# A change to a kernel

A Trainium2 kernel in raw Bass. Each change is traced through the code before it is run; then its result is given, and at the end why.

## The inputs

From the reference program:

~~~python
D_MODEL = 1024
BATCH = 1
SEQ = 512
DEPTH = 2
GRID_W = 64
CTX_LEN = 256
N_MIXERS = 2
GLA_HEADS = 4
GLA_DK = D_MODEL // 2
GLA_DV = D_MODEL
GLA_DK_HEAD = GLA_DK // GLA_HEADS
GLA_DV_HEAD = GLA_DV // GLA_HEADS
GLA_LOW_RANK = 16
GLA_GATE_NORM = 16.0
GLA_CHUNK = 64
ROPE_BASE = 10000.0
NA_HEADS = 16
NA_HEAD_DIM = D_MODEL // NA_HEADS
NA_KH = 8
NA_KW = 16
D_FF = 2816
CONV_W = 3
EPS = 1e-6
MLA_HEADS = 8
QK_NOPE_DIM = 64
QK_ROPE_DIM = 32
QK_HEAD_DIM = QK_NOPE_DIM + QK_ROPE_DIM
V_HEAD_DIM = 64
Q_LORA_RANK = 384
KV_LORA_RANK = 256
ROPE_THETA = 10000.0
Q_BLOCK = 128
RWKV_HEAD_DIM = 64
RWKV_HEADS = 4
RWKV_WIDTH = RWKV_HEADS * RWKV_HEAD_DIM
DECAY_LORA = 64
AAA_LORA = 64
GATE_LORA = 128
MV_LORA = 32
GN_EPS = 64e-5
CONV_WIDTH = 256
CONV_K = 3
D_FF_2 = 4 * D_MODEL
N_BRANCH = 3
NORM_EPS = 1e-6
GATE_COLS = N_BRANCH * D_MODEL
MLA_COLS = Q_LORA_RANK + KV_LORA_RANK + QK_ROPE_DIM
RWKV_COLS = 3 * RWKV_WIDTH + DECAY_LORA + AAA_LORA + GATE_LORA
def setup_inputs(seed=0):
    out = dict(first_inputs(seed))
    for name, value in second_inputs(seed + 1).items():
        if name != "x":
            out[name + "_2"] = value
    return out
def setup_inputs(seed=0):
    import zlib
    import numpy as np
    out = dict(_drawn_inputs(seed))
    spreads = {}
    factors = {'norm1_g': 4.235,
     'norm2_g': 4.04,
     'ffn_conv_b': 6.329,
     'gla_a_b': 3.822,
     'gla_norm_g': 7.955,
     'na_rpb': 8.0,
     'mla_q_a_norm_2': 8.0,
     'mla_kv_a_norm_2': 6.423,
     'mla_q_norm_2': 8.0,
     'mla_k_norm_2': 8.0,
     'rwkv_w2_2': 5.763,
     'rwkv_a0_2': 4.202,
     'rwkv_k_k_2': 2.858,
     'rwkv_k_a_2': 2.706,
     'rwkv_ln_w_2': 3.156,
     'rwkv_ln_b_2': 8.0,
     'rwkv_v_mu_2': 3.514,
     'rwkv_v0_2': 7.405}
    for name, (base, spread) in spreads.items():
        noise = np.random.default_rng([zlib.crc32(name.encode()), seed]).standard_normal(out[name].shape)
        drawn = base * np.exp(spread * noise) if base else spread * noise
        out[name] = __import__('jax').numpy.asarray(drawn.astype(out[name].dtype))
    for name, factor in factors.items():
        out[name] = (out[name] * factor).astype(out[name].dtype)
    return out
~~~

## The kernel

This version passes the check below. Parts that the changes do not touch are left out, as marked.

~~~python
import numpy as np
import concourse.bass as bass
import concourse.mybir as mybir
F32 = mybir.dt.float32
I32 = mybir.dt.int32
FR = mybir.dt.float32r
ALU = mybir.AluOpType
ACT = mybir.ActivationFunctionType
AX = mybir.AxisListType
D = 1024
TL, TC = 512, 256
TA = TL + TC
# ... lines 13 to 27 left out
    at, out = 0, {}
# ... lines 29 to 36 left out
    at, out = 0, {}
# ... lines 38 to 51 left out
    def at(self, *key):
        if not key or key[0] is None:
            return None, 0
        if not self.sem:
            return None, 0
        return self.sem[key[0]], self.count[key]
# ... lines 58 to 63 left out
    def then_inc(self, sem, by):
        return self
class Port:
# ... lines 67 to 69 left out
    def up(self, name, *key):
        by = 16 if self.name == "sp" else 1
        assert self.ev.maker.setdefault(name, self.name) == self.name, name
        n = self.n[name] = self.n.get(name, 0) + by
        if key or name not in self.ev.count:
            if self.ev.sem:
                assert n <= self.ev.count[(name,) + key], (name, key)
            else:
                self.ev.count[(name,) + key] = n
        if self.name != "sp":
            self.own = (name, n)
        return self.ev.sem.get(name), by
    def wait_ge(self, sem, n):
        if sem is None or n <= self.seen.get(sem.name, 0):
            return
        self.seen[sem.name] = n
        if self.eng is not None:
            self.eng.wait_ge(sem, n)
# ... lines 88 to 102 left out
    def f(self, o, i, func, bias=0.0, scale=1.0, total=None):
        self.behind()
        return self.eng.activation(o, i, func, bias=bias, scale=scale, accum_out=total) if self.eng else Nothing()
    def tt(self, o, a, b, op):
        self.behind()
        return self.eng.tensor_tensor(o, a, b, op) if self.eng else Nothing()
# ... lines 109 to 113 left out
    def stt(self, o, a, s, b, op0, op1):
        self.behind()
        return self.eng.scalar_tensor_tensor(out=o, in0=a, scalar=s, in1=b, op0=op0, op1=op1) if self.eng else Nothing()
# ... lines 117 to 119 left out
    def cp(self, o, i):
        self.behind()
        return self.eng.tensor_copy(o, i) if self.eng else Nothing()
# ... lines 123 to 154 left out
        before = []
# ... lines 156 to 160 left out
def program(nc, T, out, ctx):
    ev = Events()
    at = ev.at
# ... lines 164 to 178 left out
    NBt = ctx.enter_context(nc.sbuf_tensor("NBt", [128, 2 * TA + 2 * TL], F32))
# ... lines 180 to 192 left out
    NF = [one_pass("na_h", 0, 8 * TA), one_pass("na_l", 8 * TA + 4096, 8 * TA), one_pass("na_w", 8 * TA + 10240, 6144)]
# ... lines 194 to 196 left out
    X = Xt[:, :].rearrange("p (k t) -> p k t", k=8)
    H = Ht[:, :].rearrange("p (k t) -> p k t", k=8)
    ident, ones, bd64 = KC[:, 0:128], KC[:, 128:256], KC[:, 256:384]
    acc, rstd = NBt[:, 0:TA], NBt[:, TA:2 * TA]
    sqt = [NBt[:, 2 * TA + i * TL:2 * TA + i * TL + TL] for i in range(2)]
    MOD = [MODt[:, 96 * i:96 * i + 96].rearrange("p (n s) -> p n s", s=2) for i in range(2)]
    GN = [AT[:, 16 * j:16 * j + 16].rearrange("p (n s) -> p n s", s=2) for j in range(4)]
    XL = X[:, :, TC:TA]
    H2 = one_pass("h2_h", 4 * TL, 8 * TL)[:, :].rearrange("p (k t) -> p k t", k=8)
    vfirst = Ht[:, 2 * TL:4 * TL]
    LAT, CTX, LOW = (TC, TL), (0, TC), (0, TL)
    def like(x, o):
        return x if len(o.shape) == 2 else x.rearrange("p (a b) -> p a b", a=o.shape[1])
    def V(name, j=0, n=1):
        o, _ = VS[name]
        return SV[:, o + j:o + j + n]
# ... lines 213 to 223 left out
    def psum(*key):
        b, size = ev.bank.get(key, (0, 1))
        return PS[:, 512 * b:512 * (b + size)]
    def stream(sp, key, freed, parts):
        i = turn["slot"] % NSLOT
        turn["slot"] += 1
        before = turn["used"].get(i)
# ... lines 231 to 235 left out
        for W, k0, nk, c0, cw in parts:
            v = ring[:, o:o + nk * cw].rearrange("p (k c) -> p k c", k=nk)
            src = W[k0 * 128:(k0 + nk) * 128, c0:c0 + cw].rearrange("(k p) c -> p k c", p=128)
# ... lines 239 to 267 left out
        def act(self, act, upto):
            for j in range(self.made["act"], min(upto, len(self.specs))):
                W, k0, nk, c0, cw = self.specs[j]
                act.wait_ge(*loaded(self.name, j))
                if j >= self.n:
                    act.wait_ge(*at(*self.done(j - self.n)))
                act.f(self.view(j, 0), raw((self.name, j), nk * cw), ACT.Copy).then_inc(*act.up("w_hi", self.name, j))
                self.made["act"] = j + 1
        def dve(self, dve, upto):
            for j in range(self.made["dve"], min(upto, len(self.specs))):
                W, k0, nk, c0, cw = self.specs[j]
                dve.wait_ge(*at("w_hi", self.name, j))
                dve.tt(self.view(j, 1), raw((self.name, j), nk * cw), self.view(j, 0).bitcast(F32),
                       ALU.subtract).then_inc(*dve.up("w_lo", self.name, j))
                self.made["dve"] = j + 1
    def products(pe, ring_, split, j, nk, segs, src, ready, full, freed, half=None):
        wh, wl = split.tiles(j)
        nt = wh.shape[2] // 128
        o = {}
        for t in range(nt):
            for s in range(len(segs)):
                o[t, s], before = ring_.take(*freed(t, s))
                for x in before:
                    pe.wait_ge(*at(*x))
        pe.wait_ge(*at("w_lo", split.name, j))
        for k in range(nk):
            if half and 2 * k == nk:
                half()
            for t in range(nt):
                c = slice(128 * t, 128 * t + 128)
                for s, (t0, tn) in enumerate(segs):
                    hi, lo = src(k, t0, tn)
                    pe.wait_ge(*at(*ready(k, s)))
                    pe.mm(o[t, s][:, 0:tn], wh[:, k, c], hi, k == 0, False)
                    pe.mm(like(o[t, s][:, 0:tn], lo), wh[:, k, c], lo, False, False)
                    i = pe.mm(o[t, s][:, 0:tn], wl[:, k, c], hi, False, k == nk - 1)
                    if k == nk - 1:
                        i.then_inc(*pe.up("pr_full", *full(t, s)))
# ... lines 306 to 328 left out
    def rstd_pe(pe, rg, st, segs, names):
        for s, (t0, tn) in enumerate(segs):
            o, before = rg.take("rs_v", st, s, 0)
            emptied(pe, before)
            pe.wait_ge(*at("ones"))
            pe.wait_ge(*at(names[s], st, 7, s))
            sums_pe(pe, o, acc[:, t0:t0 + tn], tn // 128).then_inc(*pe.up("rs_full", st, s))
    def rows_pe(pe, rg, st, segs):
        for s, (t0, tn) in enumerate(segs):
            o, before = rg.take("nx", st, 7, s)
            emptied(pe, before)
            pe.wait_ge(*at("rs_v", st, s, 2))
            pe.mm(o[:, 0:tn], ones, rstd[:, t0:t0 + tn], True, True).then_inc(*pe.up("rs_full", st, s, "row"))
# ... lines 342 to 355 left out
    def rstd_of(st, s, tn):
        return psum("nx", st, 7, s)[:, 0:tn]
    def norm_dve(dve, st, segs, gain, shift, lo):
        late, z = [], 0
        def low():
            k, s, y = late.pop(0)
            hi_, lo_ = lo(k, *segs[s])
            y = like(y, lo_)
            hi_ = hi_ if len(hi_.shape) == len(lo_.shape) else like(hi_, lo_)
            dve.wait_ge(*at("nh", st, k, s))
            if shift is not None:
                dve.stt(lo_, y, shift(k, s), hi_.bitcast(F32), ALU.add, ALU.subtract).then_inc(*dve.up("nl", st, k, s))
            else:
                dve.tt(lo_, y, hi_.bitcast(F32), ALU.subtract).then_inc(*dve.up("nl", st, k, s))
        for k in range(8):
            for s, (t0, tn) in enumerate(segs):
                dve.wait_ge(*at("rs_full", st, s, "row"))
                y = sqt[z % 2][:, 0:tn]
                z += 1
                dve.stt(y, X[:, k, t0:t0 + tn], gain(k, s), rstd_of(st, s, tn), ALU.mult,
                        ALU.mult).then_inc(*dve.up("nx", st, k, s))
                if late:
                    low()
                late.append((k, s, y))
        while late:
            low()
    def norm_act(act, st, segs, shift, hi):
        z = 0
        for k in range(8):
            for s, (t0, tn) in enumerate(segs):
                act.wait_ge(*at("nx", st, k, s))
                o, y = hi(k, t0, tn)[0], sqt[z % 2][:, 0:tn]
                y = like(y, o)
                z += 1
                if shift is not None:
                    act.f(o, y, ACT.Identity, bias=shift(k, s)).then_inc(*act.up("nh", st, k, s))
                else:
                    act.f(o, y, ACT.Copy).then_inc(*act.up("nh", st, k, s))
# ... lines 394 to 454 left out
    O = ga(8 * TA).rearrange("p (k t) -> p k t", k=8)
# ... lines 456 to 500 left out
    def gla_turns(levels, chunks, bg, seen):
# ... lines 502 to 504 left out
        def ready(k):
# ... lines 506 to 553 left out
    def gla_sp(sp):
# ... lines 555 to 559 left out
        W = T["gla_w_in"][0]
# ... lines 561 to 573 left out
    def gla_pe(pe):
        rg = banks(range(8))
# ... lines 576 to 634 left out
        def ready(h):
# ... lines 636 to 663 left out
        def levels(k):
# ... lines 665 to 667 left out
            for l in range(LEV + 2):
# ... lines 669 to 681 left out
                if l >= 2:
# ... lines 683 to 686 left out
                    for x, o in enumerate(outs):
                        a = 128 * x
                        if j < 2:
                            hs = SUBS[j]
                            for b in range(0, 128, 2 * hs):
                                lo, hi = slice(b, b + hs), slice(b + hs, b + 2 * hs)
# ... lines 693 to 777 left out
    def gla_act(act):
# ... lines 779 to 792 left out
        def project(h):
            z = h % 2
            for q, scl in enumerate((128 ** -0.5, 1.0)):
                for s, (t0, tn) in enumerate((CTX, LAT)):
# ... lines 797 to 801 left out
                    act.f(QK[z][:, q, t0:t0 + tn], psum("gla_made", "g_in", h, q, s)[:, 0:tn], ACT.Copy,
                          scale=scl).then_inc(*act.up("gla_made", "g_in", h, q, s))
# ... lines 804 to 820 left out
        def gates(h):
# ... lines 822 to 828 left out
            for d in (1, 0):
# ... lines 830 to 838 left out
                act.f(EL[z][:, d, :], B2[z][:, d, :].rearrange("p (c s) -> p c s", s=CH)[:, :, lst], ACT.Exp,
                      scale=sgn).then_inc(*act.up("decay_exp", "el", h, d))
# ... lines 841 to 843 left out
        def ready(h):
# ... lines 845 to 915 left out
    def gla_dve(dve):
# ... lines 917 to 976 left out
        def ready(h):
# ... lines 978 to 1024 left out
        def chunks(k):
# ... lines 1026 to 1038 left out
            def outputs(x):
                c = 2 * seg + x
                cs = slice(c * CH, c * CH + CH)
                ov, src = O[:, 2 * h:2 * h + 2, cs], psum("o_f", k, x)[:, 0:256].rearrange("p (e t) -> p e t", e=2)
# ... lines 1043 to 1096 left out
    def gla_pool(pool):
# ... lines 1098 to 1117 left out
        def ready(h):
# ... lines 1119 to 1171 left out
        for what, f0, n, nk in ffn_groups(i):
# ... lines 1173 to 1201 left out
        if what in ("out", "down"):
# ... lines 1203 to 1206 left out
    def ffn_sp(sp, i):
        split = ffn_split(i)
        for j in range(len(split.specs)):
            split.load(sp, j)
    def ffn_pe(pe, i):
        st, segs, rg, split = f"f{i}", ffn_segs(i), banks(range(8)), ffn_split(i)
        for j, (what, f0, n, nk) in enumerate(ffn_groups(i)):
# ... lines 1214 to 1216 left out
            src, ready = {"out": (lambda k, t0, tn: mix_at(i, k, t0, tn), lambda k, s: ("mix_lo", i, k, s)),
# ... lines 1218 to 1224 left out
    def ffn_act(act, i):
        st, segs, split = f"f{i}", ffn_segs(i), ffn_split(i)
# ... lines 1227 to 1249 left out
        for j, (what, f0, n, nk) in enumerate(ffn_groups(i)):
# ... lines 1251 to 1254 left out
            for t in range(2):
                for s, (t0, tn) in enumerate(segs):
                    f = f0 + n + t
                    c = fac[f % 2][:, t0:t0 + tn]
                    if what == "gate":
# ... lines 1260 to 1262 left out
                        act.f(c, psum(*freed_by(i, j, what, f0, n)(t, s))[:, 0:tn], ACT.Identity, bias=V(f"conv_b{i}", f),
                              scale=V(f"conv_w{i}_1", f)).then_inc(*act.up("cc", st, f, s))
# ... lines 1265 to 1278 left out
    def ffn_dve(dve, i):
        st, segs, split = f"f{i}", ffn_segs(i), ffn_split(i)
        dve.after("gla" if i == 0 else "na")
        split.dve(dve, 1)
        for k in range(8):
            for s, (t0, tn) in enumerate(segs):
                hi, lo = mix_at(i, k, t0, tn)
                dve.wait_ge(*at("mix_hi", i, k, s))
                dve.tt(lo, o_at(i, k, t0, tn), hi.bitcast(F32), ALU.subtract).then_inc(*dve.up("mix_lo", i, k, s))
        for j, (what, f0, n, nk) in enumerate(ffn_groups(i)):
# ... lines 1289 to 1292 left out
            for t in range(2):
                for s, (t0, tn) in enumerate(segs):
# ... lines 1295 to 1302 left out
                    elif what == "value":
                        hi, lo = Gs(n + t, t0, tn)
# ... lines 1305 to 1308 left out
                    else:
                        k, x = n + t, X[:, n + t, t0:t0 + tn]
                        gate = MOD[i][:, (16 if what == "out" else 40) + k, f_col[s]:f_col[s] + 1]
# ... lines 1312 to 1319 left out
        for st2 in (st, "na" if i == 0 else "fin"):
# ... lines 1321 to 1360 left out
    def na_sp(sp):
        W = T["na_w_qkv"][0]
# ... lines 1363 to 1386 left out
        rg = banks(range(8))
# ... lines 1388 to 1554 left out
    def na_pool(pool):
        pool.after("f0")
        def split_pool(p, tl):
            o, n = (0, 2048) if p == "qk" else (4096, 1024)
            hi, lo = NF[2][:, o:o + n], NF[2][:, o + n:o + 2 * n]
            pool.wait_ge(*at("na_hi", p, tl))
            pool.tt(lo, raw(("na" + p, tl), n), hi.bitcast(F32), ALU.subtract).then_inc(*pool.up("na_lo", p, tl))
# ... lines 1562 to 1572 left out
    r_sum, q_sum = acc[:, TC:TA], rstd[:, TC:TA]
    def final_pe(pe):
        rg = banks(range(8))
        for j, (x, name) in enumerate(((r_sum, ("ss_p", "fin", 7, 0)), (q_sum, ("ssg", 7)))):
# ... lines 1577 to 1580 left out
        for j, x in enumerate((r_sum, q_sum)):
            o, before = rg.take(*(("fin_x", 7), ("nx", "h0", 7, 0))[j])
            emptied(pe, before)
            pe.wait_ge(*at("final", "fin_d", j))
            pe.mm(o, ones, x, True, True).then_inc(*pe.up("fin_full", j, "row"))
    def final_dve(dve):
# ... lines 1587 to 1591 left out
        dve.stt(q, sums_of(psum("final", "fin_v", 1), 4), 1 / 1024, r, ALU.mult, ALU.mult).then_inc(*dve.up("final", "fin_v", 1))
# ... lines 1593 to 1597 left out
        for j in range(2):
            dve.wait_ge(*at("fin_full", j, "row"))
        for k in range(9):
            if k < 8:
                x, y = X[:, k, TC:TA], sqt[k % 2]
                dve.stt(x, x, V("final_g", k), psum("fin_x", 7), ALU.mult, ALU.mult).then_inc(*dve.up("fin_x", k))
                dve.stt(y, x, V("attn_norm0", k), psum("nx", "h0", 7, 0), ALU.mult, ALU.mult).then_inc(*dve.up("nx", "h0", k, 0))
            if k:
                hi, lo = h2_at(k - 1)
                dve.wait_ge(*at("nh", "h0", k - 1, 0))
                dve.tt(lo, like(sqt[(k - 1) % 2], lo), like(hi.bitcast(F32), lo), ALU.subtract).then_inc(*dve.up("nl", "h0", k - 1, 0))
    def final_act(act):
        act.wait_ge(*at("final", "fin_v", 2))
        act.f(rs8, rs8, ACT.Sqrt).then_inc(*act.up("fin_r"))
        norm_act(act, "h0", (LAT,), None, h2_at)
# ... lines 1613 to 1616 left out
    def h2_made(l, k):
        return at("nl", ("h0", "a1")[l], k, 0)
    def halved(n, *key):
        o = ev.slot.get(key, 0) * SLOT
        return [ringr[:, o + p * 1024:o + p * 1024 + n].rearrange("p (k c) -> p k c", k=8) for p in (0, 1)]
    def halve_act(act, n, *key):
        o = ev.slot.get(key, 0) * SLOT + 1024
        act.wait_ge(*loaded(*key))
        act.f(ringr[:, o:o + n], raw(key, n), ACT.Copy).then_inc(*act.up("t_hi", *key))
    def halve_pool(pool, n, *key):
        o = ev.slot.get(key, 0) * SLOT
        pool.wait_ge(*at("t_hi", *key))
        pool.tt(ringr[:, o:o + n], raw(key, n), ringr[:, o + 1024:o + 1024 + n].bitcast(F32), ALU.subtract).then_inc(*pool.up("t_lo", *key))
    def tile_pe(pe, l, o, n, key, turns):
        wl, wh = halved(n, *key)
        pe.wait_ge(*at("t_lo", *key))
        for k in range(8):
            hi, lo = h2_at(k)
            pe.wait_ge(*h2_made(l, k))
            pe.mm(o, wh[:, k, :], hi, k == 0, False)
            pe.mm(like(o, lo), wh[:, k, :], lo, False, False)
            t = pe.mm(o, wl[:, k, :], hi, False, k == 7)
# ... lines 1639 to 1665 left out
    sa.at = a_at
# ... lines 1667 to 1708 left out
    def mla_sp(sp, l):
        W = T["w_in"][l]
# ... lines 1711 to 1731 left out
    def merge_sp(sp, l, gate, wb, nk, n):
        stream(sp, ("mg", l, gate, n), ("mg_full", l, gate, n), [(T["w_in"][l], 0, 8, gate * 1024 + n * 128, 128)])
        stream(sp, ("mw", l, gate, n), ("mo_full", l, gate, n), [(wb, 0, nk, n * 128, 128)])
    def merge_pe(pe, rg, l, gate, nk, src, ready):
        for n in range(8):
            o, before = rg.take("sg", l, gate, n)
            emptied(pe, before)
            for t in tile_pe(pe, l, o, 1024, ("mg", l, gate, n), True):
                if t is not None:
                    t.then_inc(*pe.up("mg_full", l, gate, n))
                yield
            wo, = slot(("mw", l, gate, n), (nk, 128))
            pe.wait_ge(*loaded("mw", l, gate, n))
            o, before = rg.take("mo", l, gate, n)
            emptied(pe, before)
            pe.wait_ge(*at(*ready))
            for k in range(nk):
                t = pe.mm(o, wo[:, k, :], src[:, k, :], k == 0, k == nk - 1)
            t.then_inc(*pe.up("mo_full", l, gate, n))
            yield
            yield
    def merge_act(act, l, gate):
        for n in range(8):
            if n < 7:
                halve_act(act, 1024, "mg", l, gate, n + 1)
            for _ in range(4):
                yield
            act.wait_ge(*at("mg_full", l, gate, n))
            if n:
                act.wait_ge(*at("mo", l, gate, n - 1))
            act.f(YB[:, 0, :], psum("sg", l, gate, n), ACT.Sigmoid).then_inc(*act.up("sg", l, gate, n))
            yield
            yield
    def merge_dve(dve, l, gate, first):
        for n in range(8):
            for _ in range(5):
                yield
            dve.wait_ge(*at("mo_full", l, gate, n))
            dve.wait_ge(*at("sg", l, gate, n))
            if n and not first:
                dve.wait_ge(*at("mg_p", l, n - 1))
            dve.tt(MG[n] if first else YB[:, 1, :], psum("mo", l, gate, n), YB[:, 0, :], ALU.mult).then_inc(*dve.up("mo", l, gate, n))
            yield
    def merge_pool(pool, l, gate, first):
        for n in range(8):
            if n < 7:
                halve_pool(pool, 1024, "mg", l, gate, n + 1)
            for _ in range(5):
                yield
            if not first:
                pool.wait_ge(*at("mo", l, gate, n))
                pool.tt(MG[n], MG[n], YB[:, 1, :], ALU.add).then_inc(*pool.up("mg_p", l, n))
            yield
    def mla_pe(pe, l):
        rg = banks(range(8))
# ... lines 1787 to 1792 left out
        for j, (k0, nk) in enumerate(M_CUT):
            wl, wh = m_in_parts(l, j)
            pe.wait_ge(*at("t_lo", "m_in", l, j))
            for k in range(k0, k0 + nk):
                pe.wait_ge(*h2_made(l, k))
                hi, lo = h2_at(k)
                for t in range(4):
                    h_ = hi[:, 128 * t:128 * t + 128]
                    l_ = lo[:, 128 * t:128 * t + 128] if k >= 4 else lo[:, t // 2, 128 * (t % 2):128 * (t % 2) + 128]
# ... lines 1802 to 1905 left out
    def m_in_parts(l, j):
        k0, nk = M_CUT[j]
        o = ev.slot.get(("m_in", l, j), 0) * SLOT
        return [z.rearrange("p (k c) -> p k c", k=nk) for z in (ringr[:, o:o + 672 * nk], M_hi[:, 672 * k0:672 * (k0 + nk)])]
    def mla_act(act, l):
# ... lines 1911 to 1916 left out
        else:
            rstd_act(act, "a1", (LAT,))
            norm_act(act, "a1", (LAT,), None, h2_at)
        halve_act(act, 1024, "cv", l, 0)
        act.after(prev_end(l))
        def front():
# ... lines 1923 to 1927 left out
            for t in range(4):
                act.wait_ge(*at("mla_in", "mi", l, t, 1))
                act.f(jq[:, 0:384], M1q[:, t, :], ACT.Square, scale=384 ** -0.5, total=ss8[:, t:t + 1]).then_inc(*act.up("mla_made", "m_sq"))
                act.f(jq[:, 384:640], M1k[:, t, 0:256], ACT.Square, scale=1 / 16, total=ss8[:, 4 + t:5 + t]).then_inc(*act.up("mla_made", "m_sq"))
                act.f(jq[:, 640:672], M1k[:, t, 256:288], ACT.Square, scale=96 ** -0.5, total=pe4[:, t:t + 1]).then_inc(*act.up("mla_made", "m_sq", l, t))
# ... lines 1933 to 1935 left out
            for c in range(5):
                act.wait_ge(*at("mla_in_full", "ct_full", l, c))
                act.f(cT[c], psum("mla_made", "ct", l, c), ACT.Identity, scale=V(f"q_a_norm{l}", c) if c < 3 else V(f"kv_a_norm{l}", c - 3)).then_inc(
                    *act.up("mla_made", "ct", l, c))
            yield 5
            for t in range(4):
# ... lines 1942 to 1944 left out
                act.f(jq.rearrange("p (b x) -> p b x", b=2), half_heads(psum("mla_in", "qn", l, t)), ACT.Square, scale=96 ** -0.5).then_inc(
                    *act.up("mla_made", "q_sq", l, t))
                act.wait_ge(*at("mla_in_full", "kv_full", l, t))
                kv = psum("mla_in", "kn", l, t).rearrange("p (h w e) -> p h w e", h=8, w=2)
                act.f(jk[:, 0:512].rearrange("p (h e) -> p h e", h=8), kv[:, :, 0, :], ACT.Square, scale=96 ** -0.5).then_inc(*act.up("mla_made", "k_sq", l, t))
# ... lines 1950 to 1953 left out
        def pair(p):
            for w in range(2):
                for hd in range(2):
# ... lines 1957 to 1959 left out
                    act.f(QKH[p % 2][w][0:96, hd, :], psum("mla_head", "qk", l, p, w, hd)[0:96, :], ACT.Identity,
                          scale=V(f"{'qk'[w]}_norm{l}")[0:96, :]).then_inc(*act.up("mla_head", "qk", l, p, w, hd))
                    yield
        def scores(it):
# ... lines 1964 to 1969 left out
            for hd in range(2):
                act.f(MP[z][:, hd, 0:n], o[:, 512 * hd:512 * hd + n], ACT.Exp, bias=mst[z][:, 2 + hd:3 + hd], scale=sc_,
# ... lines 1972 to 1986 left out
    def rope_tables(dve):
        a, k, r = rt_[0], rt_[1], rt_[2]
        dve.wait_ge(*at("ld_pos", 1))
        dve.cp(rt_[3][:, 0:4], pos4.bitcast(I32)).then_inc(*dve.up("rt"))
# ... lines 1991 to 1997 left out
        src = a
        for cc in (c1, c2, c3):
            dve.stt(r, k, -cc, src, ALU.mult, ALU.add).then_inc(*dve.up("rt"))
            src = r
# ... lines 2002 to 2007 left out
    def rope_gains(dve, l):
        dve.wait_ge(*at("mla_made", "rt_a", 1))
        for w in range(2):
            g = rgain[l][w]
            for half in range(2):
                a, b = slice(16 * half, 16 * half + 16), slice(16 - 16 * half, 32 - 16 * half)
                dve.tt(ropes[w][0][:, :, a], cosb, bc(g[:, a], 1, 4), ALU.mult).then_inc(*dve.up("rt"))
                dve.stt(ropes[w][1][:, :, a], sinb, 1.0 if half else -1.0, bc(g[:, b], 1, 4), ALU.mult, ALU.mult).then_inc(*dve.up("rt"))
    def swapped(x):
        return bass.AP(x.tensor, x.offset + 16, [list(d) for d in x.ap[:-1]] + [[-16, 2], [1, 16]])
    def mla_dve(dve, l):
# ... lines 2019 to 2021 left out
        def front():
            rope_gains(dve, l)
            for t in range(4):
                dve.wait_ge(*at("mla_in_full", "mi_full", l, t))
                dve.cp(M1q[:, t, :], psum("mla_in", "mi", l, t, 0)[:, 0:384]).then_inc(*dve.up("mla_in", "mi", l, t, 0))
                dve.cp(M1k[:, t, :], psum("mla_in", "mi", l, t, 1)[:, 0:288]).then_inc(*dve.up("mla_in", "mi", l, t, 1))
# ... lines 2028 to 2041 left out
            for t in range(4):
                dve.wait_ge(*at("mla_made", "q_sq", l, t))
# ... lines 2044 to 2082 left out
        def flip(it):
# ... lines 2084 to 2087 left out
            dve.cp(MPT[it % 2][:, :, 0:n], psum("m_pt", l, it).rearrange("p (h t) -> p h t", h=2)[:, :, 0:n]).then_inc(*dve.up("m_pt", l, it))
        def values(it):
            p, m = m_work[it]
            dve.wait_ge(*at("mo_att", l, it))
            dve.cp(OA[:, p, 128 * m:128 * m + 128], PS[:, 512 * 6 + 128 * m:512 * 6 + 128 * m + 128]).then_inc(*dve.up("m_oa", l, p, m))
        def side():
# ... lines 2094 to 2099 left out
            for n in range(2):
                dve.tt(CU[:, n, 2:514], CC[2 + n], CC[4 + n], ALU.mult).then_inc(*dve.up("conv", "yc"))
                dve.ts(YC[:, n, :], CU[:, n, 0:TL], V(f"cw{l}_0", n), None, ALU.mult, None).then_inc(*dve.up("conv", "yc"))
                for j in (1, 2):
                    dve.stt(YC[:, n, :], CU[:, n, j:j + TL], V(f"cw{l}_{j}", n), YC[:, n, :], ALU.mult, ALU.add).then_inc(*dve.up("conv", "yc"))
# ... lines 2105 to 2109 left out
    def mla_pool(pool, l):
        for j, (k0, nk) in enumerate(M_CUT):
            wl, wh = m_in_parts(l, j)
            pool.wait_ge(*at("t_hi", "m_in", l, j))
            pool.tt(wl, raw(("m_in", l, j), 672 * nk).rearrange("p (k c) -> p k c", k=nk), wh.bitcast(F32), ALU.subtract).then_inc(*pool.up("t_lo", "m_in", l, j))
# ... lines 2115 to 2136 left out
    ra.at = s_base + 8 * TL
# ... lines 2138 to 2169 left out
    M = C[:, 7, 0:128].rearrange("p (k v) -> p k v", k=2)
# ... lines 2171 to 2179 left out
    def rw_sp(sp, l):
        W = T["w_in"][l]
# ... lines 2182 to 2202 left out
    def rw_pe(pe, l):
        rg = banks(range(8))
# ... lines 2205 to 2212 left out
        def chain():
# ... lines 2214 to 2251 left out
            for j, src in enumerate((rv, a_, rk)):
                for n in range(2):
                    o, before = rg.take("rw_made", "tr_in", l, j, n)
                    emptied(pe, before)
                    for c in range(4):
                        t = pe.tr(o[:, c * 128:c * 128 + 128], src[:, n, c * 128:c * 128 + 128], ident)
# ... lines 2258 to 2388 left out
        rg = turn["rg8"] = banks(range(8))
# ... lines 2390 to 2399 left out
    def rw_act(act, l):
# ... lines 2401 to 2412 left out
        def chain():
# ... lines 2414 to 2417 left out
            for n in range(2):
                for j in range(3):
                    act.wait_ge(*at("rw_in_full", "wag_full", l, n, j))
                    o = psum("rw_made", "wag", l, n, j)
                    if j < 2:
                        act.f((s_, a_)[j][:, n, :], o, ACT.Sigmoid, bias=V(f"{('w0', 'a0')[j]}{l}", n)).then_inc(*act.up("rw_made", "wag", l, n, j))
# ... lines 2424 to 2426 left out
            if l:
                yield
                for n in range(2):
                    act.wait_ge(*at("rw_in_full", "vs_full", n))
                    act.f(kk[:, n, :], psum("rw_made", "vs", n), ACT.Sigmoid, bias=V("v0", n)).then_inc(*act.up("rw_made", "vs", n))
                    yield
            yield
            for n in range(2):
                act.wait_ge(*at("rw_in", "kk", l, n))
                act.f(rtm[0], kk[:, n, :], ACT.Square).then_inc(*act.up("rw_made", "kk_sq", l, n))
# ... lines 2437 to 2440 left out
            for n in range(2):
# ... lines 2442 to 2444 left out
                act.f(EC[:, n, :, 1:129], d4, ACT.Exp, scale=-KAP).then_inc(*act.up("rw_made", "ec"))
                act.f(EC[:, n, :, 0], lastc, ACT.Exp, scale=KAP / 2).then_inc(*act.up("rw_made", "ec"))
                act.f(EN[:, n, :], Dm[:, n, :], ACT.Exp, scale=KAP).then_inc(*act.up("rw_made", "ec"))
                act.f(wm[:, n, :], lastc, ACT.Exp, scale=-KAP / 2).then_inc(*act.up("rw_made", "ec", l, n))
# ... lines 2449 to 2494 left out
        for n in range(2):
            act.wait_ge(*at("rw_normed", "ym", l, n))
            act.f(rtm[n], yT[:, n, :], ACT.Square, scale=1 / 8).then_inc(*act.up("rw_made", "y_sq", l, n))
    def rw_dve(dve, l):
        dve.after(f"m{l}")
        dve.memset(C[:, :, 0:1], 0.0).then_inc(*dve.up("rw_in", "r_c0"))
        for n in range(8):
            dve.wait_ge(*at("rw_made", "r_c", l, n))
            dve.tt(dif[n % 2], C[:, n, 0:TL], C[:, n, 1:513], ALU.subtract).then_inc(*dve.up("rw_in", "r_mx"))
            dve.stt(mx[:, n, :], dif[n % 2], V(f"mu{l}", n), C[:, n, 1:513], ALU.mult, ALU.add).then_inc(*dve.up("rw_in", "r_mx", l, n))
        def chain():
# ... lines 2506 to 2508 left out
            if l == 0:
                dve.cp(vfirst[:, :].rearrange("p (k t) -> p k t", k=2), rv).then_inc(*dve.up("rw_in", "vf"))
            else:
                dve.memset(xv[0:32, 0:1], 0.0).then_inc(*dve.up("rw_in", "xvm_"))
                dve.wait_ge(*at("rw_made", "xv"))
                dve.tt(rtm[0][0:32, :], xv[0:32, 0:TL], xv[0:32, 1:513], ALU.subtract).then_inc(*dve.up("rw_in", "xvm_"))
                dve.stt(rtm[1][0:32, :], rtm[0][0:32, :], V("v_mu")[0:32, :], xv[0:32, 1:513], ALU.mult, ALU.add).then_inc(*dve.up("rw_in", "xvm"))
                yield
                for n in range(2):
                    dve.tt(rtm[0], vfirst[:, n * TL:n * TL + TL], rv[:, n, :], ALU.subtract).then_inc(*dve.up("rw_in", "vf"))
# ... lines 2519 to 2523 left out
            dve.ts(omk, V(f"k_a{l}", 0, 2), -1.0, 1.0, ALU.mult, ALU.add).then_inc(*dve.up("rw_in", "omk"))
            for n in range(2):
                dve.ts(kk[:, n, :], rk[:, n, :], V(f"k_k{l}", n), None, ALU.mult, None).then_inc(*dve.up("rw_in", "kk", l, n))
# ... lines 2527 to 2531 left out
                dve.ts(rtm[1], a_[:, n, :], V(f"k_a{l}", n), omk[:, n:n + 1], ALU.mult, ALU.add).then_inc(*dve.up("rw_in", "ka_"))
# ... lines 2533 to 2535 left out
            for n in range(2):
                dve.stt(rtm[n], rr[:, n, :], V(f"r_k{l}", n), rk[:, n, :], ALU.mult, ALU.mult).then_inc(*dve.up("rw_in", "rkb", l, n))
# ... lines 2538 to 2543 left out
            for n in range(2):
                c4 = cc[:, n, :].rearrange("p (c t) -> p c t", c=4)
                d4 = Dm[:, n, :].rearrange("p (c t) -> p c t", c=4)
                dve.stt(d4, bc(c4[:, :, 127], 2, 128), -0.5, c4, ALU.mult, ALU.add).then_inc(*dve.up("rw_in", "Dm", l, n))
            yield
            dve.wait_ge(*at("rw_made", "ec", l, 1))
            for n in range(2):
                dve.stt(AR[:, n, :, 0, :], v4(kk, n), -1.0, EC[:, n, :, 0:128], ALU.mult, ALU.mult).then_inc(*dve.up("rw_in", "c_ar_"))
# ... lines 2552 to 2556 left out
        def loop(n):
            hp, hds = slice(2 * n, 2 * n + 2), (2 * n, 2 * n + 1)
            dve.wait_ge(*at("rw_made", "tr_in", l, 2, 1))
            for c in range(4):
# ... lines 2561 to 2575 left out
                for step in range(4):
                    yield
                    if step < 2:
# ... lines 2579 to 2581 left out
                        dve.cp(Nt[:, hp, :], h2_(psum("rw_power", "Nt_v", l, n, c, step))).then_inc(*dve.up("rw_power", "Nt_v", l, n, c, step))
# ... lines 2583 to 2587 left out
                for hd in hds:
                    dve.wait_ge(*at("rw_inverse_full", "Rs_full", l, c, hd))
                    dve.cp(Rs[:, hd * 64:hd * 64 + 64], psum("rw_inverse", "Rs", l, c, hd)[:, 0:64]).then_inc(*dve.up("rw_inverse", "Rs", l, c, hd))
                yield
                for lv in range(1, 4):
                    yield
                    dve.wait_ge(*at("rw_inverse_full", "Wb_full", l, n, c, lv))
                    dve.cp(Wb[:, hp, :], h2_(psum("rw_inverse", "Wb", l, n, c, lv))).then_inc(*dve.up("rw_inverse", "Wb", l, n, c, lv))
# ... lines 2596 to 2607 left out
                if c < 3:
                    src = psum("st_M", l, n, c)[:, 0:64]
                    dve.wait_ge(*at("rw_out_full", "M_full", l, n, c))
                    dve.wait_ge(*at("rw_out_full", "yT_full", l, n, c))
                    if c:
                        dve.tt(M[:, n, :], src, M[:, n, :], ALU.add).then_inc(*dve.up("st_M"))
                        src = M[:, n, :]
                    dve.ts(M[:, n, :], src, wm[:, n, c:c + 1], wm[:, n, c + 1:c + 2], ALU.mult, ALU.mult).then_inc(*dve.up("st_M", l, n, c))
                yield
        rw_turns(chain(), loop, merge_dve(dve, l, 0, False))
        for n in range(2):
            dve.wait_ge(*at("rw_in_full", "ym_full", l, n))
            dve.stt(yT[:, n, :], psum("rw_normed", "ym", l, n), -1 / 64, yT[:, n, :], ALU.mult, ALU.add).then_inc(*dve.up("rw_normed", "ym", l, n))
    def rw_pool(pool, l):
        for n in range(8):
            halve_pool(pool, 1024, "rw", l, n)
        if l:
            halve_pool(pool, 256, "rv1")
        halve_pool(pool, 1024, "mg", l, 0, 0)
        def chain():
            for _ in range(9 + 3 * (l > 0)):
                yield
        def loop(n):
            for _ in range(4 * 31):
                yield
        rw_turns(chain(), loop, merge_pool(pool, l, 0, False))
# ... lines 2634 to 2639 stand in the diff
    def q_groups():
        got = [("gate", 0, n) for n in range(4)] + [("merge", 0, n) for n in range(4)]
        for q in range(4):
            got += [("up", q, n) for n in range(4)] + [("down", q, n) for n in range(4)]
        return got
    def q_split(l):
        specs = []
        for what, q, n in q_groups():
            specs.append({"gate": (T["w_in"][l], 0, 8, 1024 + n * 256, 256), "merge": (T["w_out"][l], 0, 8, n * 256, 256),
                          "up": (T["w_up"][l], 0, 8, q * 1024 + n * 256, 256),
# ... lines 2650 to 2656 stand in the diff
        split = q_split(l)
        split.load(sp, 0)
        split.load(sp, 1)
        for n in range(4):
            stream(sp, ("rw_o", l, n), ("ro_full", l, 2 * n + 1), [(T["rw_w_o"][l], 0, 2, n * 256, 256)])
            split.load(sp, n + 2)
        for j in range(6, len(split.specs)):
            split.load(sp, j)
# ... lines 2665 to 2678 stand in the diff
                    o, before = rg.take("merged", "q_tp", l, k)
                    emptied(pe, before)
                    if t == 0:
                        wb, = slot(("rw_o", l, n), (2, 256))
                        pe.wait_ge(*loaded("rw_o", l, n))
                        pe.wait_ge(*at("rw_normed", "yb", l, 1))
                    for i in range(2):
                        m = pe.mm(o, wb[:, i, 128 * t:128 * t + 128], YB[:, i, :], i == 0, i == 1)
                    m.then_inc(*pe.up("ro_full", l, k))
        pe.end(f"s{l}")
    def tail_act(act, l):
        split = q_split(l)
        split.act(act, 1)
        for n in range(2):
            act.wait_ge(*at("rw_normed", "yv", l, n, 1))
            act.f(rtm[n], rtm[n], ACT.Sqrt).then_inc(*act.up("rw_made", "yv_rs", l, n))
# ... lines 2695 to 2707 stand in the diff
                    act.wait_ge(*at("merged", "q_mg", l, k))
                    act.f(mh[:, k, :], MG[k], ACT.Copy).then_inc(*act.up("merge_made", "q_mh", l, k))
# ... lines 2710 to 2723 stand in the diff
        act.end(f"s{l}")
    def tail_dve(dve, l):
        split = q_split(l)
        split.dve(dve, 1)
        for n in range(2):
            dve.wait_ge(*at("rw_in_full", "yv_full", l, n))
            dve.ts(rtm[n], psum("rw_normed", "yv", l, n, 0), 64e-5, None, ALU.add, None).then_inc(*dve.up("rw_normed", "yv", l, n, 0))
            dve.recip(rtm[n], rtm[n]).then_inc(*dve.up("rw_normed", "yv", l, n, 1))
        split.dve(dve, 2)
        dve.wait_ge(*at("mg_p", l, 7))
        for n in range(2):
            dve.wait_ge(*at("rw_made", "yv_rs", l, n))
            dve.stt(yT[:, n, :], yT[:, n, :], V(f"ln_w{l}", n), rtm[n], ALU.mult, ALU.mult).then_inc(*dve.up("rw_normed", "yb"))
            dve.stt(yT[:, n, :], yT[:, n, :], V(f"ln_b{l}", n), bon[:, n, :], ALU.add, ALU.add).then_inc(*dve.up("rw_normed", "yb"))
# ... lines 2738 to 2745 stand in the diff
                x = XL[:, k, :]
                if what == "gate":
                    dve.wait_ge(*at("ro_full", l, k))
                    dve.wait_ge(*at("merge_made", "q_sg", l, what, q, k))
                    dve.tt(tp[t], psum("merged", "q_tp", l, k), sg[t], ALU.mult).then_inc(*dve.up("merged", "q_tp", l, k))
                    dve.tt(MG[k], MG[k], tp[t], ALU.add).then_inc(*dve.up("merged", "q_mg", l, k))
# ... lines 2752 to 2765 stand in the diff
            for n in range(1, 8):
                square_add(pool, "ss_p", st2, n, 0, LAT, (n - 1) % 2)
        pool.end(f"s{l}")
    def again_dve(dve):
        rstd_dve(dve, "a1", (LAT,))
        norm_dve(dve, "a1", (LAT,), lambda k, s: V("attn_norm1", k), None, h2_at)
    def sync(sp):
        sp.dma(SV[:, :], T["sv"][:, :]).then_inc(*sp.up("ld_sv"))
        const(sp, "ident", ident).then_inc(*sp.up("ld_id"))
        const(sp, "sel4", sel4).then_inc(*sp.up("ld_sel"))
        const(sp, "bd64", bd64).then_inc(*sp.up("ld_bd"))
        sp.dma(Xt[:, :], T["xT"][:, :]).then_inc(*sp.up("ld_x"))
        gla_sp(sp)
        ffn_sp(sp, 0)
# ... lines 2780 to 2785 left out
        for k in range(8):
            sp.wait_ge(*at("q_x", 1, "down", 3, k))
        sp.dma(out.rearrange("(k p) t -> p k t", p=128), XL).then_inc(*sp.up("stored"))
        sp.wait_ge(*at("stored"))
    def tensor(pe):
# ... lines 2791 to 2795 left out
        for l in range(2):
            if l:
                rstd_pe(pe, banks(range(8)), "a1", (LAT,), ("ss_p",))
                rows_pe(pe, banks(range(7, 8)), "a1", (LAT,))
# ... lines 2800 to 2802 left out
    def scalar(act):
        act.wait_ge(*at("ld_sv"))
        act.wait_ge(*at("ones", 1))
        act.f(scw[:, :, 0], V("c", 0, 8), ACT.Silu).then_inc(*act.up("silu", 0))
        act.f(scw[:, :, 1], V("c_ctx", 0, 8), ACT.Silu).then_inc(*act.up("silu", 1))
# ... lines 2808 to 2864 left out
def constants():
# ... lines 2866 to 2905 left out
    lo = i[:, None] > i[None, :]
    lv = [lo & (i[:, None] // 16 == i[None, :] // 16)]
    for s in (32, 64, 128):
        lv.append(lo & (i[:, None] // s == i[None, :] // s) & (i[:, None] // (s // 2) != i[None, :] // (s // 2)))
# ... lines 2910 to 2913 left out
def layout(inp):
# ... lines 2915 to 2928 left out
    for i in range(2):
# ... lines 2930 to 2937 left out
        for a, b in (("attn_norm", "attn_norm_2"), ("mlp_norm", "mlp_norm_2"), ("q_a_norm", "mla_q_a_norm_2"),
# ... lines 2939 to 2951 left out
    for m, k0 in enumerate((0, 64, 192, 256)):
        q, k = 128 * m + np.arange(128)[:, None], k0 + np.arange(256)[None, :]
        first = np.clip(q // 8 - 8, 0, 48)
        dr, dc = k % 8 - q % 8 + 7, np.clip(k // 8 - q // 8 + 15, 0, 30)
        inside = (k // 8 >= first) & (k // 8 < first + 16)
# ... lines 2957 to 2982 left out
~~~

## The check

Each version is built for the chip and then run in the instruction-level simulator with its race detector on. The run must end, and the outputs must be finite and agree with the reference within bounds. A version can fail by a data race, a semaphore race, a deadlock, NaN or inf, wrong values, a read of memory that it has not written, or a refusal by the build. The simulator fills memory that was never written with NaN and refuses most reads of bytes that still belong to an earlier tile.

## Change 1, to the kernel above

~~~diff
--- before.py
+++ after.py
@@ -2634,6 +2634,7 @@
     t8 = lambda z: z[:, :].rearrange("p (k t) -> p k t", k=8)
     mh, ml = (t8(z) for z in GF)
     sg, tp = [scr[:, z * TL:z * TL + TL] for z in (0, 1)], [scr[:, z * TL:z * TL + TL] for z in (2, 3)]
+    row = acc[:, 0:TL]
     upt = [scr[:, 24 * TL + z * TL:25 * TL + z * TL] for z in range(2)]
     ms_at = lambda k, t0, tn: (MF[0][:, k * TL:k * TL + TL], MF[0][:, (8 + k) * TL:(9 + k) * TL])
     mg_at = lambda k, t0, tn: (MF[1][:, k * TL:k * TL + TL], MF[1][:, (8 + k) * TL:(9 + k) * TL])
@@ -2650,7 +2651,7 @@
                           "down": (T["w_down"][l], 8 * q, 8, n * 256, 256)}[what])
         return Split(f"q{l}", specs, MF[2], 2, lambda j: ("pr_full", f"q{l}", j, 1, 0))
     def q_freed(l, what, q, n):
-        return lambda t, s: {"gate": ("merge_made", "q_sg"), "up": ("mlp_made", "q_up")}.get(what, ("q_x",)) + (l, what, q, 2 * n + t)
+        return lambda t, s: {"gate": ("merge_made", "q_sg"), "up": ("mlp_low", "q_up")}.get(what, ("q_x",)) + (l, what, q, 2 * n + t)
     def last_down(l, q):
         return ("pr_full", f"q{l}", 7 + 8 * q, 1, 0)
     def tail_sp(sp, l):
@@ -2665,14 +2666,15 @@
     def tail_pe(pe, l):
         rg, split = turn["rg8"], q_split(l)
         for j, (what, q, n) in enumerate(q_groups()):
-            if what == "up" and q == 0 and n == 0:
-                rstd_pe(pe, rg, f"p{l}", (LAT,), ("ss_p",))
-                rows_pe(pe, rg, f"p{l}", (LAT,))
+            first = what == "up" and q == 0 and n == 0
             src, ready = {"gate": (h2_at, lambda k, s: ("nl", ("h0", "a1")[l], k, 0)),
                           "merge": (lambda k, t0, tn: (mh[:, k, :], ml[:, k, :]), lambda k, s: ("merged", "q_ml", l, k)),
                           "up": (ms_at, lambda k, s: ("nl", f"p{l}", k, s)),
                           "down": (mg_at, lambda k, s: ("mlp_low", "q_lo", l, q, k))}[what]
-            products(pe, rg, split, j, 8, (LOW,), src, ready, lambda t, s: (f"q{l}", j, t, s), q_freed(l, what, q, n))
+            products(pe, rg, split, j, 8, (LOW,), src, ready, lambda t, s: (f"q{l}", j, t, s), q_freed(l, what, q, n),
+                     (lambda: rstd_pe(pe, rg, f"p{l}", (LAT,), ("ss_p",))) if first else None)
+            if first:
+                rows_pe(pe, rg, f"p{l}", (LAT,))
             if what == "gate":
                 for t in range(2):
                     k = 2 * n + t
@@ -2695,13 +2697,12 @@
         for j, (what, q, n) in enumerate(q_groups()):
             if what == "up" and q == 0 and n == 0:
                 rstd_act(act, f"p{l}", (LAT,))
-                norm_act(act, f"p{l}", (LAT,), None, ms_at)
             split.act(act, j + 2)
             for t in range(2):
                 k = 2 * n + t
-                act.wait_ge(*at("pr_full", f"q{l}", j, t, 0))
-                o = psum(*q_freed(l, what, q, n)(t, 0))
                 if what == "gate":
+                    act.wait_ge(*at("pr_full", f"q{l}", j, t, 0))
+                    o = psum(*q_freed(l, what, q, n)(t, 0))
                     if n:
                         act.wait_ge(*at("merged", "q_tp", l, k - 2))
                     act.f(sg[t], o, ACT.Sigmoid).then_inc(*act.up("merge_made", "q_sg", l, what, q, k))
@@ -2710,14 +2711,14 @@
                 elif what == "merge" or what == "down" and q == 3 and l == 0:
                     st2 = f"p{l}" if what == "merge" else "a1"
                     act.wait_ge(*at("q_x", l, what, q, k))
+                    if what == "merge":
+                        act.f(ms_at(k, 0, TL)[0], XL[:, k, :], ACT.Identity, scale=V(f"mlp_norm{l}", k)).then_inc(*act.up("nh", st2, k, 0))
                     if k >= 3:
                         act.wait_ge(*at("ss_p", st2, k - 2, 0))
                     square_act(act, st2, k, 0, LAT, (k - 1) % 2)
                 elif what == "up":
-                    if n or q:
-                        act.wait_ge(*at("mlp_low", "q_lo", l, q if n else q - 1, (k - 2) % 8))
-                    act.f(upt[t], o, ACT.Relu).then_inc(*act.up("mlp_made", "q_up", l, what, q, k))
-                    act.wait_ge(*at("mlp_low", "q_c2", l, q, k))
+                    act.wait_ge(*at("mlp_low", "q_up", l, what, q, k))
+                    act.f(upt[t], upt[t], ACT.Square).then_inc(*act.up("mlp_made", "q_sq"))
                     if q:
                         act.wait_ge(*at(*last_down(l, q)))
                     act.f(mg_at(k, 0, TL)[0], upt[t], ACT.Copy).then_inc(*act.up("mlp_made", "q_hi", l, q, k))
@@ -2738,8 +2739,10 @@
             dve.tt(YB[:, n, :], yT[:, n, :], g_[:, n, :], ALU.mult).then_inc(*dve.up("rw_normed", "yb", l, n))
         for j, (what, q, n) in enumerate(q_groups()):
             if what == "up" and q == 0 and n == 0:
+                split.dve(dve, j + 2)
                 rstd_dve(dve, f"p{l}", (LAT,))
-                norm_dve(dve, f"p{l}", (LAT,), lambda k, s: V(f"mlp_norm{l}", k), None, ms_at)
+                dve.wait_ge(*at("rs_full", f"p{l}", 0, "row"))
+                dve.cp(row, rstd_of(f"p{l}", 0, TL)).then_inc(*dve.up("nx", f"p{l}", 7, 0))
             split.dve(dve, j + 2)
             for t in range(2):
                 k = 2 * n + t
@@ -2752,14 +2755,20 @@
                     dve.wait_ge(*at("merge_made", "q_mh", l, k))
                     dve.tt(ml[:, k, :], MG[k], mh[:, k, :].bitcast(F32), ALU.subtract).then_inc(*dve.up("merged", "q_ml", l, k))
                 elif what == "up":
-                    hi, lo = mg_at(k, 0, TL)
-                    dve.wait_ge(*at("mlp_made", "q_up", l, what, q, k))
-                    dve.tt(upt[t], upt[t], upt[t], ALU.mult).then_inc(*dve.up("mlp_low", "q_c2", l, q, k))
-                    dve.wait_ge(*at("mlp_made", "q_hi", l, q, k))
-                    dve.tt(lo, upt[t], hi.bitcast(F32), ALU.subtract).then_inc(*dve.up("mlp_low", "q_lo", l, q, k))
+                    dve.wait_ge(*at("pr_full", f"q{l}", j, t, 0))
+                    dve.stt(upt[t], psum(*q_freed(l, what, q, n)(t, 0)), 0.0, row, ALU.max, ALU.mult).then_inc(*dve.up("mlp_low", "q_up", l, what, q, k))
                 else:
                     dve.wait_ge(*at("pr_full", f"q{l}", j, t, 0))
                     dve.tt(x, psum(*q_freed(l, what, q, n)(t, 0)), x, ALU.add).then_inc(*dve.up("q_x", l, what, q, k))
+            for k in (2 * n, 2 * n + 1):
+                if what == "merge":
+                    hi, lo = ms_at(k, 0, TL)
+                    dve.wait_ge(*at("nh", f"p{l}", k, 0))
+                    dve.stt(lo, XL[:, k, :], V(f"mlp_norm{l}", k), hi.bitcast(F32), ALU.mult, ALU.subtract).then_inc(*dve.up("nl", f"p{l}", k, 0))
+                elif what == "up":
+                    hi, lo = mg_at(k, 0, TL)
+                    dve.wait_ge(*at("mlp_made", "q_hi", l, q, k))
+                    dve.tt(lo, upt[k % 2], hi.bitcast(F32), ALU.subtract).then_inc(*dve.up("mlp_low", "q_lo", l, q, k))
         dve.end(f"s{l}")
     def tail_pool(pool, l):
         for st2 in (f"p{l}", "a1")[:2 - l]:
~~~

### Trace

1. The diff, hunk by hunk.
 - `row = acc[:, 0:TL]` names NBt columns 0 to 511 as a new buffer.
 - `q_freed` for "up" changes from ("mlp_made","q_up"), made by ACT, to ("mlp_low","q_up"), made by DVE.
 - `tail_pe`: `rstd_pe` moves into the first up product through `half`, and `rows_pe` follows that product.
 - `tail_act`: `norm_act` is gone. Merge gains an Identity write of `ms_at(k)[0]` that ups "nh". Up gains an in-place Square of `upt[t]`. The pr_full wait stays only for the printed gate branch.
 - `tail_dve`: `split.dve(dve, j + 2)` is added before `rstd_dve`, `norm_dve` becomes one copy into `row`, up becomes an `stt` from PSUM, and a second loop over k writes the low parts.

2. Arithmetic. The old value is relu(W(g·x·r))². The new one multiplies x by g only, takes max(·,0) times `row`, then squares. The factor r is positive and is one value per token column, so the two agree. The low part is x·g minus hi, which matches hi = x·g. The values hold on paper.

3. Does `row` clobber live sums? `rstd_pe` reads `acc[:, 256:768]`, and `row` covers 0 to 511, so 256 to 511 overlap. The copy waits for "rs_full" row. That matmul waits for `rs_v` 2, and DVE made `rs_v` after the sum matmul's "rs_full". The sums are therefore read before the copy. At l=0, the a1 squares write acc again during down q=3. ACT's `square_act` there follows `q_x, 0, down, 3, k`, which DVE ups after its last up `stt` (q=3, n=3). Each printed DVE method begins with `self.behind()`, and the up instructions precede that one. No early overwrite is visible. Other users of acc columns 0 to 255 stand in lines left out.

4. PSUM banks. The first up product takes two banks, then the sums bank at k=4 (`2 * k == nk`, nk=8), then the row bank. The row bank's release name is ("nx", p, 7, 0), which the new `dve.cp` ups. The up banks are released by ("mlp_low","q_up"), upped by the `stt` that reads them. The `stt` has one PSUM tensor input, and `row` lies in SBUF; the Trainium skill's PSUM page allows at most one tensor input from PSUM. These operands are legal.

5. Up's hand-off. For q=0, n=0: DVE writes `upt[0]` and `upt[1]`; ACT waits on q_up, squares in place, copies to hi and ups q_hi; DVE's second loop waits on q_hi and writes lo. The next n's `stt` on the same `upt` sits behind both lo reads on DVE, and those wait for ACT's last read. For q=1 ACT waits `last_down(l, 0)` before hi, and lo waits on hi. This ring has no visible hole.

6. Merge's hand-off. DVE ups q_x for 2n and 2n+1, then waits on "nh" of each. ACT waits only on q_x, writes hi, then waits on ss_p k−2, made by the pool. For k=3 that is ss_p 1, which needs squares already issued. No cycle shows here. Whether MF[0] is still live during merge depends on allocation lines left out.

7. The moved `split.dve`. How far has each engine split the weights when j=8, the first "up" (four gates and four merges precede it)? `dve(dve, upto)` handles indices below upto. At j=7 both engines call with 9, so index 8 is done on both. The new line at j=8 calls `split.dve(dve, 10)`, so DVE must now handle index 9, whose first line is `dve.wait_ge(*at("w_hi", self.name, j))`.

8. Who makes w_hi of index 9? Only `Split.act`, by `act.up("w_hi", self.name, j)`. ACT reaches index 9 in `split.act(act, j + 2)` at j=8, and in ACT's loop that line stands after `rstd_act(act, f"p{l}", (LAT,))`. The earlier calls are `split.act(act, 1)` and then 2, 3 up to 9 over j=0 to 7. Nothing makes index 9 sooner.

9. Can ACT get past `rstd_act` while DVE stands at that wait? DVE calls `rstd_dve` only after the new split. The body of `rstd_act` is left out. The printed lines still narrow it. "rs_v" is DVE's name: the sums bank is released by `rs_v, st, s, 0`, and `rows_pe` waits for `rs_v, st, s, 2`. The two printed parallels put the ACT square root after DVE work: `final_act` waits on `fin_v` 2 before its Sqrt, and the tail's Sqrt of `rtm` waits on `yv` 1, the DVE reciprocal. A `rstd_act` of that form waits on `rs_v`, made by `rstd_dve`.

10. The cycle, then. DVE waits for w_hi 9 before `rstd_dve`. ACT waits in `rstd_act` for `rs_v` from `rstd_dve` before making w_hi 9. The Trainium skill's PSUM page calls the ScalarE and VectorE queues strict FIFO, so neither engine can skip ahead. PE does not help: its first up product needs w_lo 8, which is made, reaches the sums at k=4, then stops at `rows_pe` on `rs_v` 2. In the old order DVE ran `rstd_dve` first and split index 9 afterwards, with ACT matching it. The only way out is a `rstd_act` that reads the sums straight from PE, and the printed release name and the two parallels speak against that.

11. Remaining places. The new call at j=8 makes the later `split.dve(dve, j + 2)` empty, which is harmless. ACT's index 9 also needs done(7), the "pr_full" of j=7, which PE supplies earlier. The "mlp_made" name keeps ACT as its only maker and "mlp_low" keeps DVE, so the maker assertion holds.

12. Weighing. The arithmetic, the banks and the `upt` ring close on printed lines. The overlap of `row` with acc closes by the q_x order. The moved split sets DVE and ACT waiting on each other at j=8 of l=0, and it does so on every schedule, given a `rstd_act` that waits on DVE. The forecast is a deadlock, with that unseen body as the remaining doubt.

Verdict before the run: it deadlocks (chance of passing: 13 in 100).

### Result

The version deadlocked.

~~~text
DeadlockException: Deadlock detected!
simulate(): machine quiescent with 9 timeline(s) still parked — deadlock:
  Core 0: DVE waits for ACT, ACT waits for DVE.
  Core 0: DVE is stuck at I-30602 (EventSemaphore, just before kernel.py:108): w_hi (Sem166) is 85 and must be >= 86. ACT I-23743 (Activation, kernel.py:105) would add 1, but comes 4 instructions after I-23738, where ACT is stuck; 70 more instructions would add to it.
  Core 0: ACT is stuck at I-23738 (EventSemaphore, just before kernel.py:105): rs_v (Sem191) is 21 and must be >= 23. DVE I-30606 (TensorScalarPtr, kernel.py:113) would add 1, but comes 3 instructions after I-30602, where DVE is stuck; 8 more instructions would add to it.
  Core 0: SP is stuck at I-619 (DMACopy, kernel.py:102): w_lo (Sem204) is 85 and must be >= 86. DVE I-30603 (TensorTensor, kernel.py:108) would add 1, but comes 1 instruction after I-30602, where DVE is stuck; 70 more instructions would add to it.
  Core 0: PE is stuck at I-14074 (Matmult, kernel.py:98): rs_v (Sem191) is 21 and must be >= 24. DVE I-30606 (TensorScalarPtr, kernel.py:113) would add 1, but comes 3 instructions after I-30602, where DVE is stuck; 8 more instructions would add to it.
  Core 0: PL is stuck at I-33563 (EventSemaphore, just before kernel.py:108): sq (Sem155) is 72 and must be >= 74. ACT I-24018 (Activation, kernel.py:105) would add 1, but comes 158 instructions after I-23738, where ACT is stuck; 15 more instructions would add to it.
~~~

## Trying a fix

Step 10 found this cycle. DVE I-30602 needs `w_hi` 86 for index 9, made by ACT I-23743; ACT I-23738 needs `rs_v` 23, due from DVE I-30606. The repair keeps the early DVE split and gives ACT the same order.

~~~diff
--- before.py
+++ after.py
@@ -2697,4 +2697,5 @@
         for j, (what, q, n) in enumerate(q_groups()):
             if what == "up" and q == 0 and n == 0:
+                split.act(act, j + 2)
                 rstd_act(act, f"p{l}", (LAT,))
             split.act(act, j + 2)
~~~

ACT now makes `w_hi` of index 9 before `rstd_act`. It needs only that load and `pr_full` of j=7, which PE can reach before the norm, so DVE passes its split and makes `rs_v`. The later `split.act` call becomes empty and counts stay equal. The remaining risk is a hidden fault: `row` lies over `acc`, and `MF[0]` is written during merge, with its allocation left out. A pass is more likely than not. Chance of passing: 80 in 100.

The patched version passed the check.

The pass confirms that the crossed waits were the only fault the check meets here; the patched version was not run on a chip. The patch cures the fault and keeps the early DVE split; ACT's root now also stands behind the load of index 9. Dropping DVE's added call is another place to mend, which was not run. One correction: "`rs_v` 23, due from DVE I-30606" is short, since that instruction adds 1 to 21, the first of two missing increments.

## Why change 1 failed

DVE and ACT each owed the other an increment that lay behind its own wait. Before the change `rstd_dve` stood ahead of DVE's split of index 9, as `rstd_act` did on ACT. The skill's PSUM page gives ScalarE and VectorE strict FIFO queues, so a chip would hang too.

The trace in hindsight. The forecast was right. Steps 7 to 10 decided it. Step 9 inferred `rstd_act`'s wait from printed parallels because its body is left out; the message confirms it. Step 12's l=0 holds: 40 groups per layer leave 30 + 40 = 70 later w_hi increments, as printed.

Step 5 is false in "For q=1 ACT waits `last_down(l, 0)` before hi": the code calls `last_down(l, q)`, so q=1 waits on index 7 + 8 = 15, the last down of q=0, while `last_down(l, 0)` would be index 7, the last merge. Its conclusion on `upt` does not depend on this. Steps 3 and 6 left some unseen lines open; the patched version passed with `row` over `acc` and the merge writes to `MF[0]` in place.

To carry over. When a prefetch step is moved ahead of a handshake on one engine, find the engine that makes what the prefetch waits for, and check that its matching step is not still behind its own wait in that handshake.
